# Retuning of engine assignment and issue order across the step kernel: weight splits, head-0 rope, cross-attention steps, gate outputs, and the down-projection and final-norm tail

A Trainium2 kernel in Tile, reviewed for correctness before it was run.

## The reference

~~~python
import jax, jax.numpy as jnp
from jax import lax
import numpy as np
D_MODEL = 1024
BATCH = 1
SEQ = 1024
DEPTH = 1
DEC_BATCH = 8
DEC_SEQ = 4
PAST_LEN = 8192
PAGE_SIZE = 128
RET_HEADS = 4
RET_DK = D_MODEL // 8
RET_DV = 2 * RET_DK
RET_QK = RET_HEADS * RET_DK
RET_V = RET_HEADS * RET_DV
RET_CHUNK = 128
ROPE_BASE = 10000.0
SG_GROUPS = 4
SG_GW = D_MODEL // 8
SG_W = SG_GROUPS * SG_GW
SG_CHUNK = 128
X_HEADS = 4
X_DH = D_MODEL // 8
X_W = X_HEADS * X_DH
MEM_LEN = 256
N_BRANCH = 3
D_FF = 2816
CONV_W = 3
EPS = 1e-6
IN_WIDTHS = (RET_QK, RET_QK, RET_V, RET_V, SG_W, SG_W, X_W, N_BRANCH * D_MODEL)
IN_COLS = sum(IN_WIDTHS)
kernel_name = "retention_sgu_memxattn_convffn_step"
F32 = jnp.float32
def _rmsnorm(x, g):
    xf = x.astype(F32)
    y = xf * lax.rsqrt(jnp.mean(xf * xf, axis=-1, keepdims=True) + EPS)
    return (y * g.astype(F32)).astype(x.dtype)
def _stdnorm(xf):
    mu = jnp.mean(xf, axis=-1, keepdims=True)
    var = jnp.mean(jnp.square(xf - mu), axis=-1, keepdims=True)
    return (xf - mu) * lax.rsqrt(var + EPS)
def _rope(x, pos):
    d = x.shape[-1]
    inv = ROPE_BASE ** (-jnp.arange(0, d, 2, dtype=F32) / d)
    ang = pos.astype(F32)[:, None] * inv[None, :]
    cos = jnp.cos(ang)[None, :, None, :]
    sin = jnp.sin(ang)[None, :, None, :]
    x1, x2 = x[..., : d // 2], x[..., d // 2:]
    return jnp.concatenate([x1 * cos - x2 * sin, x1 * sin + x2 * cos], axis=-1)
def _retention_chunk(S, qkv, lg):
    q, k, v = qkv
    C = q.shape[1]
    n = jnp.arange(C, dtype=F32)
    diff = n[:, None] - n[None, :]
    causal = diff >= 0
    dmat = jnp.where(causal[None], jnp.exp(jnp.where(causal, diff, 0.0)[None] * lg[:, None, None]), 0.0)
    scores = jnp.einsum('bchd,bshd->bhcs', q, k) * dmat[None]
    inner = jnp.einsum('bhcs,bshe->bche', scores, v)
    q_decay = jnp.exp((n + 1.0)[:, None] * lg[None, :])
    cross = jnp.einsum('bchd,bhde->bche', q, S) * q_decay[None, :, :, None]
    k_decay = jnp.exp((C - 1.0 - n)[:, None] * lg[None, :])
    S_new = jnp.exp(C * lg)[None, :, None, None] * S + jnp.einsum('bchd,bche->bhde', k * k_decay[None, :, :, None], v)
    return S_new, inner + cross
def _retention_branch(q, k, v, g, pos, S0, gn_g, chunk):
    B, L = q.shape[:2]
    lg = jnp.log1p(-jnp.exp2(-5.0 - jnp.arange(RET_HEADS, dtype=F32)))
    qh = _rope(q.astype(F32).reshape(B, L, RET_HEADS, RET_DK), pos)
    kh = _rope(k.astype(F32).reshape(B, L, RET_HEADS, RET_DK), pos) * (RET_DK ** -0.5)
    vh = v.astype(F32).reshape(B, L, RET_HEADS, RET_DV)
    nc = L // chunk
    to_chunks = lambda t: jnp.swapaxes(t.reshape(B, nc, chunk, *t.shape[2:]), 0, 1)
    S_fin, o = lax.scan(lambda S, c: _retention_chunk(S, c, lg), S0.astype(F32),
                        (to_chunks(qh), to_chunks(kh), to_chunks(vh)))
    o = jnp.swapaxes(o, 0, 1).reshape(B, L, RET_HEADS, RET_DV)
    o = _stdnorm(o) * gn_g.astype(F32)
    out = jax.nn.silu(g.astype(F32)) * o.reshape(B, L, RET_V)
    return out.astype(q.dtype), S_fin
def _sgu_branch(u, v, ln_g, ws, bs):
    B, L, _ = u.shape
    C = min(SG_CHUNK, L)
    nc = L // C
    vn = _stdnorm(v.astype(F32)) * ln_g.astype(F32)
    vg = vn.reshape(B, nc, C, SG_GROUPS, SG_GW)
    w = jnp.tril(ws[:, :C, :C].astype(F32))
    bias = jnp.swapaxes(bs[:, :C].astype(F32), 0, 1)
    mixed = jnp.einsum('gts,bnsgc->bntgc', w, vg) + bias[None, None, :, :, None]
    out = u.astype(F32) * mixed.reshape(B, L, SG_W)
    return out.astype(u.dtype), vn.astype(u.dtype)
def _mem_kv(mem, g, w):
    B, M, _ = mem.shape
    kv = _rmsnorm(mem, g) @ w
    k, v = jnp.split(kv, 2, axis=-1)
    return k.reshape(B, M, X_HEADS, X_DH), v.reshape(B, M, X_HEADS, X_DH)
def _xattn(q, mk, mv):
    B, L, _ = q.shape
    qh = q.astype(F32).reshape(B, L, X_HEADS, X_DH)
    s = jnp.einsum('blhd,bmhd->bhlm', qh, mk.astype(F32)) * (X_DH ** -0.5)
    p = jax.nn.softmax(s, axis=-1)
    o = jnp.einsum('bhlm,bmhd->blhd', p, mv.astype(F32))
    return o.reshape(B, L, X_W).astype(q.dtype)
def _mixer_block(x, pos, S0, mk, mv, norm_g, w_in, b_gate, ret_gn_g, sg_ln_g, sg_ws, sg_bs,
                 w_br_ret, w_br_sg, w_br_x, w_o, ret_chunk):
    B, L, _ = x.shape
    h = _rmsnorm(x, norm_g)
    p = h @ w_in
    cuts = np.cumsum(IN_WIDTHS)[:-1].tolist()
    q, k, v, g, su, sv, xq, gt = jnp.split(p, cuts, axis=-1)
    o_ret, S_new = _retention_branch(q, k, v, g, pos, S0, ret_gn_g, ret_chunk)
    o_sg, v_rows = _sgu_branch(jax.nn.gelu(su), jax.nn.gelu(sv), sg_ln_g, sg_ws, sg_bs)
    o_x = _xattn(xq, mk, mv)
    g_ret, g_sg, g_x = jnp.split(jax.nn.sigmoid(gt + b_gate), N_BRANCH, axis=-1)
    merged = g_ret * (o_ret @ w_br_ret) + g_sg * (o_sg @ w_br_sg) + g_x * (o_x @ w_br_x)
    return x + merged @ w_o, S_new, v_rows
def _ffn_block(x, prev, norm_g, w_up, conv_w, conv_b, w_down):
    L = x.shape[1]
    z = _rmsnorm(x, norm_g) @ w_up
    zp = jnp.concatenate([prev.astype(z.dtype), z], axis=1)
    zc = conv_b + sum(conv_w[j] * zp[:, j:j + L] for j in range(CONV_W))
    a, b = jnp.split(zc, 2, axis=-1)
    return x + (jax.nn.gelu(a) * b) @ w_down, zp[:, L:]
def setup_inputs(seed: int = 0) -> dict:
    key = jax.random.key(seed)
    ks = jax.random.split(key, 32)
    nrm = lambda i, shape, s: jax.random.normal(ks[i], shape, F32) * s
    return {
        "x_prompt": nrm(0, (BATCH, SEQ, D_MODEL), 1.0),
        "x_sample": nrm(1, (DEC_BATCH, DEC_SEQ, D_MODEL), 1.0),
        "mem_prompt": nrm(2, (BATCH, MEM_LEN, D_MODEL), 1.0),
        "state_ret": nrm(3, (DEPTH, DEC_BATCH, RET_HEADS, RET_DK, RET_DV), 0.1),
        "state_conv": nrm(4, (DEPTH, DEC_BATCH, CONV_W - 1, 2 * D_FF), 1.0),
        "cache_mem_k": nrm(5, (DEPTH, DEC_BATCH, MEM_LEN, X_HEADS, X_DH), 1.0),
        "cache_mem_v": nrm(6, (DEPTH, DEC_BATCH, MEM_LEN, X_HEADS, X_DH), 1.0),
        "norm_mix_g": 1.0 + nrm(7, (DEPTH, D_MODEL), 0.02),
        "w_in": nrm(8, (DEPTH, D_MODEL, IN_COLS), D_MODEL ** -0.5),
        "b_gate": nrm(9, (DEPTH, N_BRANCH * D_MODEL), 0.01),
        "ret_gn_g": 1.0 + nrm(10, (DEPTH, RET_HEADS, RET_DV), 0.02),
        "sg_ln_g": 1.0 + nrm(11, (DEPTH, SG_W), 0.02),
        "sg_ws": nrm(12, (DEPTH, SG_GROUPS, SG_CHUNK, SG_CHUNK), SG_CHUNK ** -0.5),
        "sg_bs": 1.0 + nrm(13, (DEPTH, SG_GROUPS, SG_CHUNK), 0.01),
        "mem_norm_g": 1.0 + nrm(14, (DEPTH, D_MODEL), 0.02),
        "w_mem_kv": nrm(15, (DEPTH, D_MODEL, 2 * X_W), D_MODEL ** -0.5),
        "w_br_ret": nrm(16, (DEPTH, RET_V, D_MODEL), RET_V ** -0.5),
        "w_br_sg": nrm(17, (DEPTH, SG_W, D_MODEL), SG_W ** -0.5),
        "w_br_x": nrm(18, (DEPTH, X_W, D_MODEL), X_W ** -0.5),
        "w_o": nrm(19, (DEPTH, D_MODEL, D_MODEL), D_MODEL ** -0.5),
        "norm_ffn_g": 1.0 + nrm(20, (DEPTH, D_MODEL), 0.02),
        "w_up": nrm(21, (DEPTH, D_MODEL, 2 * D_FF), D_MODEL ** -0.5),
        "conv_w": nrm(22, (DEPTH, CONV_W, 2 * D_FF), CONV_W ** -0.5),
        "conv_b": nrm(23, (DEPTH, 2 * D_FF), 0.01),
        "w_down": nrm(24, (DEPTH, D_FF, D_MODEL), D_FF ** -0.5),
        "norm_final_g": 1.0 + nrm(25, (D_MODEL,), 0.02),
    }
def reference(x_prompt, x_sample, mem_prompt, state_ret, state_conv, cache_mem_k, cache_mem_v,
              norm_mix_g, w_in, b_gate, ret_gn_g, sg_ln_g, sg_ws, sg_bs, mem_norm_g, w_mem_kv,
              w_br_ret, w_br_sg, w_br_x, w_o, norm_ffn_g, w_up, conv_w, conv_b, w_down, norm_final_g):
    Bp, Lp, _ = x_prompt.shape
    Bs, Ls, _ = x_sample.shape
    pos_p = jnp.arange(Lp, dtype=jnp.int32)
    pos_s = PAST_LEN + jnp.arange(Ls, dtype=jnp.int32)
    xp, xs = x_prompt, x_sample
    ret_p, conv_p, mk_p_l, mv_p_l, ret_s, conv_s, sgv_s = [], [], [], [], [], [], []
    for l in range(DEPTH):
        mk_p, mv_p = _mem_kv(mem_prompt, mem_norm_g[l], w_mem_kv[l])
        S0 = jnp.zeros((Bp, RET_HEADS, RET_DK, RET_DV), F32)
        xp, Sp, _ = _mixer_block(xp, pos_p, S0, mk_p, mv_p, norm_mix_g[l], w_in[l], b_gate[l],
                                 ret_gn_g[l], sg_ln_g[l], sg_ws[l], sg_bs[l], w_br_ret[l],
                                 w_br_sg[l], w_br_x[l], w_o[l], min(RET_CHUNK, Lp))
        c0 = jnp.zeros((Bp, CONV_W - 1, 2 * D_FF), xp.dtype)
        xp, cp = _ffn_block(xp, c0, norm_ffn_g[l], w_up[l], conv_w[l], conv_b[l], w_down[l])
        xs, Ss, vs = _mixer_block(xs, pos_s, state_ret[l], cache_mem_k[l], cache_mem_v[l],
                                  norm_mix_g[l], w_in[l], b_gate[l], ret_gn_g[l], sg_ln_g[l],
                                  sg_ws[l], sg_bs[l], w_br_ret[l], w_br_sg[l], w_br_x[l], w_o[l], Ls)
        xs, cs = _ffn_block(xs, state_conv[l], norm_ffn_g[l], w_up[l], conv_w[l], conv_b[l], w_down[l])
        ret_p.append(Sp.astype(x_prompt.dtype))
        conv_p.append(cp)
        mk_p_l.append(mk_p)
        mv_p_l.append(mv_p)
        ret_s.append(Ss.astype(x_sample.dtype))
        conv_s.append(cs)
        sgv_s.append(vs)
    y_prompt = _rmsnorm(xp, norm_final_g)
    y_sample = _rmsnorm(xs, norm_final_g)
    return (y_prompt, y_sample, jnp.stack(ret_p), jnp.stack(conv_p), jnp.stack(mk_p_l),
            jnp.stack(mv_p_l), jnp.stack(ret_s), jnp.stack(conv_s), jnp.stack(sgv_s))
_first_inputs = setup_inputs
def setup_inputs(seed=0):
    import zlib
    import numpy as np
    out = dict(_first_inputs(seed))
    spreads = {}
    factors = {'b_gate': 8.0,
     'ret_gn_g': 8.0,
     'sg_ln_g': 2.778,
     'sg_bs': 8.0,
     'mem_norm_g': 2.884,
     'norm_ffn_g': 2.883,
     'conv_b': 7.955,
     'norm_final_g': 2.804}
    for name, (base, spread) in spreads.items():
        noise = np.random.default_rng([zlib.crc32(name.encode()), seed]).standard_normal(out[name].shape)
        drawn = base * np.exp(spread * noise) if base else spread * noise
        out[name] = __import__('jax').numpy.asarray(drawn.astype(out[name].dtype))
    for name, factor in factors.items():
        out[name] = (out[name] * factor).astype(out[name].dtype)
    return out
_narrow_inputs = setup_inputs
def setup_inputs(seed=0):
    out = dict(_narrow_inputs(seed))
    wider = {'cache_mem_k': 4.81,
     'cache_mem_v': 3.77,
     'ret_gn_g': 3.99,
     'sg_ln_g': 3.12,
     'sg_bs': 6.82,
     'mem_norm_g': 3.24,
     'norm_final_g': 3.15}
    for name, times in wider.items():
        mean = out[name].mean()
        out[name] = (mean + times * (out[name] - mean)).astype(out[name].dtype)
    return out
_drawn_inputs = setup_inputs
def setup_inputs(seed=0):
    import zlib
    import numpy as np
    out = dict(_drawn_inputs(seed))
    spreads = {}
    factors = {}
    for name, (base, spread) in spreads.items():
        noise = np.random.default_rng([zlib.crc32(name.encode()), seed]).standard_normal(out[name].shape)
        drawn = base * np.exp(spread * noise) if base else spread * noise
        out[name] = __import__('jax').numpy.asarray(drawn.astype(out[name].dtype))
    for name, factor in factors.items():
        out[name] = (out[name] * factor).astype(out[name].dtype)
    return out
~~~

## The kernel before

This version passed the check below.

Parts that the change does not touch are left out, as marked.

~~~python
from collections import deque
from contextlib import ExitStack
import concourse.bass as bass
import concourse.tile as tile
from concourse import mybir
from concourse._compat import with_exitstack
F32 = mybir.dt.float32
F32R = mybir.dt.float32r
AF = mybir.ActivationFunctionType
ALU = mybir.AluOpType
AX = mybir.AxisListType
P = 128
D = 1024
TP = 1024
NSAMP = 32
T = TP + NSAMP
CH = ((0, 384), (384, 384), (768, 288))
H = 4
DK = 128
DV = 256
MEM = 256
NUP = 44
NFF = 22
EPS = 1e-6
THREE = ((0, 0), (0, 1), (1, 0))
NSLOT = 40
VNM, VMN, VBG, VGN, VNF, VFN = 0, 8, 16, 40, 48, 56
NV = 64
VCW, VCB = 16 * NUP, 19 * NUP
NHC = VCB + NUP
CDM, CQM, CDS, CKD, CEQ, CKS, CES, CKM, CED = 0, 128, 384, 512, 516, 520, 524, 528, 536
NC_ = 540
def slab_order():
# ... lines 34 to 37 left out
    o += [("su", 2), ("vm", 0, 0), ("vm", 0, 1), ("su", 3), ("vm", 1, 0), ("vm", 1, 1)]
    o += [("sv", 0, 0), ("sv", 0, 1), ("xq", 0), ("sv", 1, 0), ("sv", 1, 1)]
    o += [("xq", m) for m in range(1, 4)]
    o += [("gb", m) for m in range(8)]
    o += [("gc", m) for m in range(8)]
    o += [("ga", m) for m in range(8)]
    o += [("bs", j) for j in range(4)]
    o += [("bx", j) for j in range(4)]
    o += [("br", m) for m in range(8)]
    o += [("wo", m, s) for s in range(2) for m in range(8)]
    for j in range(NFF):
        o += [("up", j), ("up", NFF + j)]
    o += [("dn", j) for j in range(NFF)]
    return o
SLABS = slab_order()
GATE0, GATE1 = SLABS.index(("gc", 2)), SLABS.index(("bs", 0))
FAST0, FAST1 = SLABS.index(("up", 1)), SLABS.index(("dn", 0))
PAIRS = {j: (("up", j), ("up", NFF + j)) for j in range(1, NFF)}
NG = 100
GKEYS = [("gc", m) for m in range(2, 8)] + [("ga", m) for m in range(8)]
PAIRS.update({NG + i: (GKEYS[2 * i], GKEYS[2 * i + 1]) for i in range(len(GKEYS) // 2)})
HW, QW = 528, 264
HA, HB = 248, 280
LO_DVE = [k for i, k in enumerate(SLABS) if k[0] in ("km", "vm") and i % 2] + [("sv", 0, 0), ("sv", 0, 1)]
@with_exitstack
def step_kernel(ctx: ExitStack, tc: tile.TileContext, xT, memT, wslab, cst, ident_d, rope, vec, sgc, sgm, sgs,
                sret, kc, vc, hist, yT, sretp, cstate, ckT, cv, srets, sgv):
    nc = tc.nc
    cp = ctx.enter_context(tc.tile_pool(name="cp", bufs=1))
    wp = ctx.enter_context(tc.tile_pool(name="wp", bufs=1))
    sp = ctx.enter_context(tc.tile_pool(name="sp", bufs=1))
    app = ctx.enter_context(tc.tile_pool(name="app", bufs=2, space=bass.MemoryType.PSUM))
    pctx = ctx.enter_context(ExitStack())
    mpp = pctx.enter_context(tc.tile_pool(name="mpp", bufs=2, space=bass.MemoryType.PSUM))
    dp = ctx.enter_context(tc.tile_pool(name="dp", bufs=1, space=bass.MemoryType.DRAM))
    def slot(name, dt=F32, shape=None):
        return sp.tile(shape or [P, T], dt, tag="S", name=name, bufs=NSLOT)
    def small(name, shape, bufs=2):
        return cp.tile(shape, F32, tag=name, name=name, bufs=bufs)
    def mp():
        return mpp.tile([P, 3, 512], F32, tag="mp", name="mp")
    def ap():
        return app.tile([P, 512], F32, tag="ap", name="ap")
    def dma(out, in_):
        nc.sync.dma_start(out=out, in_=in_)
    def mm(out, l, r, start=True, stop=True):
# ... lines 84 to 86 left out
    def vtt(out, a, b, op):
        nc.vector.tensor_tensor(out=out, in0=a, in1=b, op=op)
    def ptt(out, a, b, op):
        nc.gpsimd.tensor_tensor(out=out, in0=a, in1=b, op=op)
    def stt(out, a, s, b, op0, op1):
# ... lines 92 to 99 left out
    def w_dma():
        i = wst["d"]
        if i < wst["end"] and i - wst["p"] < 2:
            t = wp.tile([P, 1024], F32, tag="wr", name="wr", bufs=2)
# ... lines 104 to 106 left out
    def w_prep():
# ... lines 108 to 111 left out
        if wst["max"] == 3:
            hi = wp.tile([P, 1024], F32R, tag="wh", name="wh", bufs=3)
            lo = wp.tile([P, 1024], F32R, tag="wl", name="wl", bufs=3)
        else:
            hi, lo = slot("whs", F32R, [P, 1024]), slot("wls", F32R, [P, 1024])
        nc.scalar.copy(out=hi, in_=raw)
        (vtt if SLABS[i] in LO_DVE else ptt)(lo, raw, f(hi), ALU.subtract)
        hil[SLABS[i]] = (hi, lo)
        wst["p"] += 1
# ... lines 121 to 130 left out
    def w_ahead():
        if wst["live"] < wst["max"] and wst["p"] < wst["end"]:
            w_prep()
    gens, side = deque(), deque()
    rate = [0.0, 0.0]
    def step():
        while gens:
# ... lines 138 to 143 left out
    wait = []
    def later(n, fn):
        wait.append([n, fn])
    def hook(w=1.0):
        for e in wait:
            e[0] -= 1
        while wait and wait[0][0] <= 0:
            wait.pop(0)[1]()
        if side:
            (side.popleft() or int)()
        rate[1] += rate[0] * w
        while rate[1] >= 1.0:
            rate[1] -= 1.0
            step()
    def drain():
        while step():
            pass
    def fm2(ka, kb, ops, order):
        ps = (mp(), mp())
        ws = [[x.rearrange("p (k c) -> p k c", c=P) for x in w_get(key)] for key in (ka, kb)]
        for e in order:
# ... lines 165 to 172 left out
            for x, y in [(t, c) for c in chunks for t in terms] if k == 0 else [(t, c) for t in terms for c in chunks]:
                (i, (a, r)), (c, (c0, w)) = x, y
                mm(ps[u][:, c, 0:w], a[:, k, :], r[:, c0:c0 + w], start=(k == 0 and i == 0),
                   stop=(k == 7 and i == 2))
            if e in ((0, 5), (1, 5)):
                w_ahead()
# ... lines 179 to 181 left out
    def fm(key, ops, kbase=0, free=True):
# ... lines 183 to 185 left out
        ps = mp()
        n = len(ops)
        for k in range(n):
            rh, rl = ops[k]
            for i, (a, r) in enumerate(((hv, rh), (hv, rl), (lv, rh))):
                for c, (c0, w) in enumerate(CH):
                    mm(ps[:, c, 0:w], a[:, kbase + k, :], r[:, c0:c0 + w],
                       start=(k == 0 and i == 0), stop=(k == n - 1 and i == 2))
            if k == 0 or k == 3:
                w_ahead()
# ... lines 196 to 199 left out
    def tm(keys, ops, evac, xsum):
        ws = [w_get(k) for k in keys]
        wv = [(a.rearrange("p (k c) -> p k c", c=256), b.rearrange("p (k c) -> p k c", c=256)) for a, b in ws]
        for g in range(3):
            ps = mp()
            for s in range(2):
                wh, wl = wv[s]
                for t in range(3 * g, 3 * g + 3):
# ... lines 208 to 222 left out
                    if t < 8:
                        hook()
                if g == 0 and s == 1:
                    w_ahead()
            for j in range(3):
# ... lines 228 to 234 left out
        for k in keys:
            w_free(k)
    def split(src, name, sub=ptt):
        shape = list(src.shape)
        hi = slot(name + "h", F32R, shape)
# ... lines 240 to 254 left out
    def rstd_cols(src, w, dst, s3, fine=False, slow=False):
# ... lines 256 to 261 left out
        a = ap()[:, 0:w]
        mm(a, ones, hi, stop=False)
        mm(a, ones, lo, start=False)
        t = slot("rn")
        rstd_sum(a, dst, t[:, 0:w])
# ... lines 267 to 270 left out
    def rstd_all(src):
# ... lines 272 to 278 left out
        for c0, w in CH:
            a = ap()[:, 0:w]
            mm(a, ones, hi[:, c0:c0 + w], stop=False)
            mm(a, ones, lo[:, c0:c0 + w], start=False)
            rstd_sum(a, rst[:, c0:c0 + w], ms[:, c0:c0 + w])
            yield
# ... lines 285 to 289 left out
    with tc.manual_schedule():
        vecs = cp.tile([P, NV], F32, name="vecs")
        ident = cp.tile([P, P], F32, name="ident")
        ones = cp.tile([P, P], F32R, name="ones")
        epst = cp.tile([P, 1], F32, name="epst")
        nhalf = cp.tile([P, 9], F32, name="nhalf")
        rst = cp.tile([P, T], F32, name="rst")
        rtok = cp.tile([P, 9], F32, name="rtok")
        xs = cp.tile([P, 512], F32R, name="xs")
        xr = [slot("xr") for _ in range(8)]
        raw = [wp.tile([P, 1024], F32, tag="wr", name="wr", bufs=2) for _ in range(2)]
        first = [[wp.tile([P, 1024], F32R, tag=x, name=x, bufs=3) for x in ("wh", "wl")] for _ in range(2)]
# ... lines 302 to 314 left out
        cB = slot("cB")
        nc.vector.memset(f(ones), 1.0)
        nc.vector.memset(nhalf, -0.5)
        warm = cp.tile([P, 9], F32, name="warm")
# ... lines 319 to 355 left out
        YA, YB = 14, 3
# ... lines 357 to 384 left out
                for i in range(2):
                    nc.gpsimd.tensor_copy(xs[:, 64 * k + 32 * i:64 * k + 32 * i + 32], f(hops[k][i][:, TP:T]))
            vtt(early["q"], early["q"], rst, ALU.mult)
            yield
            vtt(early["k"], early["k"], rst, ALU.mult)
            yield
            vtt(cosT, cosT, rst, ALU.mult)
            yield
            vtt(sinT, sinT, rst, ALU.mult)
            yield
        early = {}
        gens.append(xnorm())
        def rope_evac(ps, name):
            sw = slot("sw")
            out = slot(name)
            for o, i, c in zip(seg(out), psv(ps), seg(cosT)):
                vtt(o, i, c, ALU.mult)
            for (a, b) in ((0, 64), (64, 0)):
                for o, i in zip(seg(sw), psv(ps)):
                    nc.scalar.copy(out=o[a:a + 64], in_=i[b:b + 64])
            ptt(sw, sw, sinT, ALU.mult)
            later(4, lambda: vtt(out, out, sw, ALU.add))
            return out
        def silu_evac(ps):
            th = slot("th")
            out = slot("silu")
            scaled(out, ps)
            act(th, out, AF.Tanh, scale=0.5)
            later(3, lambda: stt(out, th, 1.0, out, ALU.add, ALU.mult))
            return out
        gam = [1.0 - 2.0 ** (-5 - h) for h in range(H)]
        outq = []
        def retention(h, qt, kt, silu, V, st, s3, s0, s0s):
            V8 = lambda n, x=0: V[x][n // 4][:, (n % 4) * 256:(n % 4) * 256 + 256]
            ot = [slot("ort"), slot("ort")]
            onb = (cB[:, NC_:NC_ + 2 * DV], st[:, 0:2 * DV])
            rts = {}
            S = [None]
            qs = qt[:, TP:T]
            ks = kt[:, TP:T]
            qm = st[:, 0:256].rearrange("p (b t) -> p b t", b=8)
            kdm = [None]
            fast = h < H - 1
# ... lines 428 to 433 left out
            def norm_rows(src, dst, M, eps):
# ... lines 435 to 441 left out
                if copied:
                    nc.scalar.copy(out=dst, in_=src)
                ptt(rs[0:M], mv[0:M, 1:2], eps, ALU.add)
                ptt(rs[0:M], rs[0:M], nhalf[0:M, 0:1], ALU.pow)
                defer.append(lambda: nc.vector.tensor_scalar(out=dst, in0=dst, scalar1=mv[0:M, 0:1], scalar2=rs[0:M],
                                                             op0=ALU.subtract, op1=ALU.mult))
# ... lines 448 to 469 left out
            def B(n):
# ... lines 471 to 474 left out
                for o in range(2):
                    for j, (x, y) in enumerate(terms):
                        c0 = i * 512 + 256 * x + o * P
                        mm(a[:, o * 256:(o + 1) * 256], rt[:, c0:c0 + P], V8(n, y), start=(j == 0),
                           stop=(j == len(terms) - 1 and (o == 0 or n == 0)))
                if n:
                    mm(a[:, 256:512], qt[:, n * P:(n + 1) * P], S[0], start=False)
# ... lines 482 to 499 left out
            def SA():
# ... lines 501 to 508 left out
                vtt(s3[64:96, 256:416], st[64:96, 768:928], f(s3[64:96, 256:416]), ALU.subtract)
                ptt(kdm[0][0:96], f(s3[0:96, 288:416]).unsqueeze(1).to_broadcast([96, 8, P]),
                    cB[0:96, CKM:CKM + 8].unsqueeze(2).to_broadcast([96, 8, P]), ALU.mult)
                if not fast:
# ... lines 513 to 542 left out
            def SB(i):
# ... lines 544 to 549 left out
                if i % 2:
                    later(2, lambda: dma(srets[h, :, 4 * (i // 2):4 * (i // 2) + 4, :], t))
            def SD():
                a = ap()
# ... lines 554 to 566 left out
            fin_s = S[0]
            later(4, lambda: dma(sretp[h], fin_s))
            later(4, lambda: dma(scr[2 * h], ot[0]))
            later(4, lambda: dma(scr[2 * h + 1], ot[1]))
        mops = []
        mss = []
        scr = [dp.tile([P, T], F32, name=f"scr{i}") for i in range(16)]
        scx = [dp.tile([P, T], F32, name=f"scx{i}") for i in range(8)]
# ... lines 575 to 600 left out
        for h in range(H):
# ... lines 602 to 621 left out
            V = [[slot("V", F32R if fast else F32) for _ in range(2)] for _ in range(2 if fast else 1)]
# ... lines 623 to 673 left out
        mrs = cp.tile([P, 2], F32, name="mrs")
# ... lines 675 to 762 left out
        lmv = cp.tile([P, 9, 2], F32, name="lmv")
        lrs = cp.tile([P, 9], F32, name="lrs")
        def ln_row(t):
            M = P if t < 8 else 32
# ... lines 767 to 776 left out
        def sgu():
# ... lines 778 to 798 left out
            for g in range(4):
                ptt(su[g][:, TP:T], su[g][:, TP:T], t[:, g * 32:g * 32 + 32], ALU.mult)
                later(4, lambda g=g: dma(scr[8 + g], su[g]))
            yield
        xq = []
        kcl, vcl = {}, {}
        def kc_load(h):
# ... lines 806 to 814 left out
        ksl, qsl = {}, {}
        def QS(h):
            if h < len(xq) and h not in qsl:
                qsl[h] = split(xq[h], "xq", vtt)
                xq[h] = None
        def KS(h, i):
            if h < H:
                ksl.setdefault(h, {})[i] = split(kcl[h][i], "kc")
        def xattn(h):
            KT, VM = ktv
            QS(h)
            kcs = kcl.pop(h)
            vcs = vcl.pop(h)
# ... lines 828 to 866 left out
            def XB(p):
# ... lines 868 to 875 left out
                vtt(t[:, 512:1024], a, f(t)[:, 0:512], ALU.subtract)
            def XC(p):
                a = ap()
                for half in range(2):
                    for j, (x, y) in enumerate(THREE):
                        c0 = 512 * y + half * 256
                        mm(a[:, 0:256], VM[x][:, half * 512 + h * P:half * 512 + (h + 1) * P], pt[p][:, c0:c0 + 256],
                           start=(half == 0 and j == 0), stop=(half == 1 and j == 2))
                nc.vector.tensor_copy(ox[:, p * 256:(p + 1) * 256], a[:, 0:256])
                pt.pop(p)
# ... lines 886 to 905 left out
            def YB():
# ... lines 907 to 913 left out
                for half in range(2):
                    for j in range(2):
                        (ptt if j else vtt)(pm3[:, half, :, j, :],
                                            f(phl[:, half, j, :]).unsqueeze(1).to_broadcast([P, 8, 32]), qmask, ALU.mult)
            yc = [None]
            def YC(i):
# ... lines 920 to 923 left out
                for b in range(4 * i, 4 * i + 4):
                    for half in range(2):
                        j = 2 * (b % 4) + half
                        n = 2 * b + half
                        if n:
                            mm(o[0:32], pm3[:, half, b, 0, :], vl[:, j, :], start=False, stop=False)
                        mm(o[0:64], pm3[:, half, b].rearrange("p a t -> p (a t)"), vh[:, j, :], start=(n == 0),
                           stop=(n == 15))
                        if n == 0:
                            mm(o[0:32], pm3[:, 0, 0, 0, :], vl[:, 0, :], start=False, stop=False)
                if i == 1:
                    vc_load(h + 1)
                    d = ys[0:32, 256:384]
                    nc.scalar.copy(out=d, in_=o[32:64])
                    vtt(d, o[0:32], d, ALU.add)
            def YD():
                a = ap()
                nc.tensor.transpose(a[:, 0:32], ys[0:32, 256:384], ident[0:32, 0:32])
                nc.vector.tensor_copy(ox[:, TP:T], a[:, 0:32])
            for fn, *a in ((XA, 0), (YA, 0), (XA, 1), (YA, 1), (XB, 0), (VS, 0), (XB, 1), (XC, 0), (VS, 1), (XA, 2), (YB,),
                           (XC, 1), (XB, 2), (XA, 3), (YC, 0), (XC, 2), (KS, h + 1, 0), (XB, 3), (YC, 1),
                           (KS, h + 1, 1), (XC, 3), (QS, h + 1), (YD,)):
                while defer:
                    defer.pop(0)()
                fn(*a)
                if fn not in (VS, KS, QS):
                    yield
            later(4, lambda: dma(scr[12 + h], ox))
        def reload(idx, dst):
            raw = {}
            for j in range(2):
                raw[j] = slot("opr")
                dma(raw[j], scr[idx[j]])
            for j in range(len(idx)):
                yield
                dst.append(split(raw.pop(j), "op"))
                if j + 2 < len(idx):
                    raw[j + 2] = slot("opr")
                    dma(raw[j + 2], scr[idx[j + 2]])
        scale = float(DK) ** -0.5
        def sv_unit(fh):
            def sv_evac(t, o):
                act(vt(t)[:, fh * 256:(fh + 1) * 256], o, AF.Gelu_apprx_tanh,
# ... lines 967 to 970 left out
        def xq_unit(m):
            ps = fm(("xq", m), hops)
            t = slot("xq")
            for o, i, r in zip(seg(t), psv(ps), seg(rst)):
                stt(o, i, scale, r, ALU.mult, ALU.mult)
            xq.append(t)
        rate[0] = 1.0
        sv_unit(0)
        xq_unit(0)
# ... lines 980 to 982 left out
        sv_unit(1)
        later(4, lambda: dma(sgv, sgS[0:32, 512:1024]))
        rate[0] = 1.05
        gens.append(sgu())
        def first_keys():
            for i in range(2):
                KS(0, i)
                yield
                yield
# ... lines 992 to 996 left out
        X = {}
        def x_split(name, k, src, sub):
            while len(X.setdefault(name, [])) <= k // 2:
                X[name].append((slot("xh", F32R), slot("xl", F32R)))
            hi, lo = xop(name, k)
# ... lines 1002 to 1010 left out
        def f_dma(j):
            if j in PAIRS:
                fraw[j] = [wp.tile([P, 1024], F32, tag="wr", name="wr", bufs=2) for _ in range(2)]
                for t, key in zip(fraw[j], PAIRS[j]):
                    dma(t, wslab[SLABS.index(key)])
        def f_parts(j, names, src, own=False, sub=ptt):
            if own:
                hi, lo = slot("fh", F32R, [P, 1024]), slot("fl", F32R, [P, 1024])
            else:
                hi = wp.tile([P, 1024], F32R, tag="wh", name="wh", bufs=3)
                lo = wp.tile([P, 1024], F32R, tag="wl", name="wl", bufs=3)
# ... lines 1022 to 1027 left out
        fsum = {}
        def f_sums(j, sub, sub34=ptt):
            a11, a12, a21, a22 = f_quads(j)
            fsum[j] = (slot("fs"), slot("fs"))
# ... lines 1032 to 1034 left out
            return lambda: (sub34(s3, a11, a21, ALU.subtract), sub34(s4, a12, s2, ALU.subtract))
        def f_prep0(j, own=False, sub=ptt):
            fw[j] = {}
            f_parts(j, ("a11", "a12"), fraw[j][0], own, sub)
        def f_prep1(j, own=False, sub=ptt):
            f_parts(j, ("s2", "s3"), fsum[j][0][:, 0:1024], own, sub)
        def f_prep2(j, own=False, sub=ptt):
            f_parts(j, ("s1", "s4"), fsum[j][1][:, 0:1024], own, sub)
        def f_prep3(j, sub=ptt):
            a22 = f_quads(j)[3]
            t = slot("f22", F32R)
# ... lines 1046 to 1051 left out
        def prod(w, name, ps=None, start=True, stop=True, tick=None, cutlast=True):
            if ps is None:
                ps = bpp.tile([P, 2, 512], F32, tag="bp", name="bp", bufs=3)
            ch = ((0, 0, HA), (1, HA, HB)) if cutlast and name in ("B12", "B22", "T1") else ((0, 0, QW), (1, QW, QW))
            wh, wl = [x.rearrange("p (k c) -> p k c", c=P) for x in w]
            for k in range(4):
                xh, xl = xop(name, k)
                for i, (a, r) in enumerate(((wh, xh), (wh, xl), (wl, xh))):
                    for q, c0, n in ch:
                        mm(ps[:, q, 0:n], a[:, k, :], r[:, c0:c0 + n], start=(start and k == 0 and i == 0),
                           stop=(stop and k == 3 and i == 2))
                if tick:
                    tick()
# ... lines 1065 to 1074 left out
        sg = [[dp.tile([P, T], F32, name=f"sg{b}{m}") for m in range(8)] for b in range(3)]
        BR = {"ga": 0, "gb": 1, "gc": 2}
        def gate_out(t, key):
            br, m = BR[key[0]], key[1]
            act(t, t, AF.Tanh, scale=0.5, bias=vecs[:, VBG + 8 * br + m:VBG + 8 * br + m + 1])
            later(3, lambda: dma(sg[br][m], t))
        def gate(key):
            ps = fm(key, hops)
            t = slot("th")
# ... lines 1084 to 1086 left out
        def g_load():
            hg.append(slot("hx"))
            dma(hg[-1], xT[len(hg) - 1])
        def g_scale(k):
            stt(hg[k], hg[k], vecs[:, VNM + k:VNM + k + 1], rst, ALU.mult, ALU.mult)
# ... lines 1092 to 1096 left out
        def g2(k):
            if k % 2 == 0:
                gt.append(slot("t2"))
            vtt(gt[k // 2][:, (k % 2) * HW:(k % 2 + 1) * HW], gh(k + 4, 1), gh(k, 0), ALU.subtract)
        g2v = lambda k: gt[k // 2][:, (k % 2) * HW:(k % 2 + 1) * HW]
        def g3(k):
            vtt(gh(k, 1), gh(k + 4, 1), gh(k, 1), ALU.subtract)
        def g4(k):
            vtt(gh(k + 4, 0), gh(k + 4, 0), g2v(k), ALU.subtract)
        B22s = lambda k: x_split("B22", k, gh(k + 4, 1), vtt)
        G2s = lambda k: x_split("T2", k, g2v(k), vtt)
        G1s = lambda k: x_split("T1", k, gh(k, 0), vtt)
        G3s = lambda k: x_split("T3", k, gh(k, 1), vtt)
        G4s = lambda k: x_split("T4", k, gh(k + 4, 0), vtt)
        both = lambda fn, k: lambda: (fn(k), fn(k + 1))
        gsum = []
        for m in range(8):
            if m == 6:
                side.extend([g_load] * 8)
            if m == 7:
                side.extend([lambda k=k: g_scale(k) for k in range(8)])
            gate(("gb", m))()
        drain()
        rate[0] = 0.0
        side.extend([lambda: f_dma(NG), lambda: G0s(0), both(G0s, 1), lambda: f_prep0(NG), both(G0s, 3), both(G0s, 5),
                     lambda: G0s(7), lambda: gsum.append(f_sums(NG, vtt, vtt))])
        gate(("gc", 0))()
        side.extend([lambda: gsum[0](), lambda: f_prep2(NG, sub=vtt), both(g1, 0), both(g1, 2),
                     lambda: f_prep3(NG, sub=vtt), both(g2, 0), both(g2, 2)])
        out1 = [gate(("gc", 1))]
        pctx.close()
        bpp = pctx.enter_context(tc.tile_pool(name="bpp", bufs=3, space=bass.MemoryType.PSUM))
        todo = deque([
            both(B22s, 0), both(B22s, 2), both(G2s, 0), both(G2s, 2), out1[0], lambda: f_prep1(NG, sub=vtt),
            both(g3, 0), both(g3, 2), both(G3s, 0), both(G3s, 2), None, both(G1s, 0), both(G1s, 2), both(g4, 0),
            both(g4, 2), None, both(G4s, 0), both(G4s, 2)])
        def do():
            for e in wait:
                e[0] -= 1
            while wait and wait[0][0] <= 0:
                wait.pop(0)[1]()
            if todo:
                (todo.popleft() or int)()
# ... lines 1140 to 1142 left out
        def g_get(lst, br, n):
            while len(lst) < min(n, 8):
                lst.append(slot("th"))
                dma(lst[-1], sg[br][len(lst) - 1])
        for j in range(NG, NG + len(GKEYS) // 2):
            ka, kb = PAIRS[j]
            first, last = j == NG, j + 1 not in PAIRS
# ... lines 1150 to 1189 left out
            if nxt:
                f_prep1(j + 1, sub=vtt if first else ptt)
            else:
                next(bg)
# ... lines 1194 to 1212 left out
        mpp = pctx.enter_context(tc.tile_pool(name="mpp3", bufs=2, space=bass.MemoryType.PSUM))
# ... lines 1214 to 1247 left out
        for m in range(8):
# ... lines 1249 to 1252 left out
            for half in range(2):
                t = slot("mg", F32R)
                src = acc[m][:, half * HW:(half + 1) * HW]
                nc.scalar.copy(out=t[:, 0:HW], in_=src)
                ptt(t[:, HW:2 * HW], src, f(t)[:, 0:HW], ALU.subtract)
                mops[half].append(t)
        x2c = []
# ... lines 1260 to 1344 left out
        bpp = pctx.enter_context(tc.tile_pool(name="bpp2", bufs=3, space=bass.MemoryType.PSUM))
# ... lines 1346 to 1367 left out
        sca = [dp.tile([P, T], F32, name=f"sca{i}") for i in range(NFF)]
# ... lines 1369 to 1391 left out
        def ticks():
            for e in wait:
                e[0] -= 1
            while wait and wait[0][0] <= 0:
                wait.pop(0)[1]()
        h = hs
        B1 = lambda k: ("B12", "B22")[k // 4]
        A = lambda k: (h_scale(k, 1), x_split(B1(k), k % 4, h(k, 1), None))
        L = lambda k, sub: x_low(B1(k), k % 4, h(k, 1), sub)
# ... lines 1401 to 1439 left out
        for half in range(2):
            pss = [None, None]
            for s, r in ((0, 0), (1, 0), (0, 1), (1, 1)) if half == 0 else ((0, 0), (0, 1), (1, 0), (1, 1)):
                pss[r] = prod([x[:, 512 * s:512 * s + 512] for x in wab[r]], f"B{s + 1}{half + 1}", pss[r], s == 0, s == 1,
                              do)
                if s:
                    z_put(pss[r], half, *z0[r])
                    if half:
                        w_free(("up", NFF * r))
        rate[0] = 0.0
        x2t = []
        oraw = {}
        acts = {}
        def x2_load(ms):
            for m in ms:
                x2t.append(slot("x2"))
                dma(x2t[m], scx[m])
        def a_load(j):
            if j < NFF:
                oraw[j] = slot("opr")
                dma(oraw[j], sca[j])
        def a_split(j):
            if j < NFF:
                acts[j] = split(oraw.pop(j), "ac", vtt if j == NFF - 1 else ptt)
        pa, pb = conv
        d = fw.pop(1)
# ... lines 1466 to 1473 left out
        put(prod(d["s2"], "T2", tick=do), r, p1)
        f_sums(2, ptt)()
        pa.first()
        pa.tap(1)
# ... lines 1478 to 1514 left out
        for j in range(2, NFF):
# ... lines 1516 to 1525 left out
            if last:
                wst.update(d=FAST1, p=FAST1, live=0, end=len(SLABS), max=6)
                first_dn = first_down()
            put(prod(d["a11"], "B11"), p1)
# ... lines 1530 to 1570 left out
            n = prod(d["a22"], "T4")
            z_put(n, 0, *zb, u3)
            ticks()
        def last_conv():
            pa, pb = conv
            pb.first()
            pa.tap(1)
            yield
            pa.tap(0)
            pa.gelu()
            yield
            pb.tap(1)
            yield
            pb.tap(0)
            yield
            conv_end(NFF - 1, pa, pb)
            yield
        next(first_dn)
        pctx.close()
        mpp = pctx.enter_context(tc.tile_pool(name="mpp2", bufs=2, space=bass.MemoryType.PSUM))
        gens.append(last_conv())
        rate[0] = 1.0
        def dn_get(g):
            ws = []
            for j in (2 * g, 2 * g + 1):
                hi, lo = w_get(("dn", j))
                ws.append((hi.rearrange("p (k c) -> p k c", c=P), lo.rearrange("p (k c) -> p k c", c=P)))
            return ws
        def terms(g, ws):
            r = []
            for x in range(2):
                ah, al = acts[2 * g + x]
                r += [(ws[x][0], ah), (ws[x][1], ah), (ws[x][0], al)]
            return r
        def dn_free(g):
            for j in (2 * g, 2 * g + 1):
                w_free(("dn", j))
                del acts[j]
        def down(g):
            ws = dn_get(g)
            tr = terms(g, ws)
            for m in range(8):
                ps = mp()
                for i, (a, r) in enumerate(tr):
                    for c, (c0, w) in enumerate(CH):
                        mm(ps[:, c, 0:w], a[:, m, :], r[:, c0:c0 + w], start=(i == 0), stop=(i == 5))
                for o, i in zip(seg(x2t[m]), psv(ps)):
                    vtt(o, o, i, ALU.add)
                if m in (1, 3, 5):
                    w_ahead()
                if m in (2, 4):
                    a_split(2 * g + m // 2 + 1)
                    a_load(2 * g + m // 2 + 3)
                hook()
            dn_free(g)
        G = NFF // 2
        FG = 2
        for g in range(G - FG):
            down(g)
        for j in range(NFF - 2 * FG + 2, NFF):
            a_split(j)
        ssf = slot("ssf")
        rsy = slot("rsy")
        sy3 = slot("sy3", F32R)
        FCH = ((0, 512), (512, 288), (800, 256))
        def fin(c):
            c0, w = FCH[c]
            r = rsy[:, c0:c0 + w]
            yield
            yield from rstd_cols(ssf[:, c0:c0 + w], w, r, sy3, fine=True)
            for m in range(0, 8, 2):
                y = slot("y", shape=[P, 2, 512])
                for i in range(2):
                    ptt(y[:, i, 0:w], x2t[m + i][:, c0:c0 + w], r, ALU.mult)
                later(2, lambda m=m, y=y: dma(yT[m:m + 2, :, c0:c0 + w].rearrange("m p t -> p m t"), y[:, :, 0:w]))
                yield
        def fin_last(sqs):
            c0, w = FCH[2]
            r = rsy[:, c0:c0 + w]
            a = ap()[:, 0:w]
            mm(a, ones, sy3[:, 0:w], stop=False)
            mm(a, ones, sy3[:, w:2 * w], start=False, stop=False)
            for i in range(2):
                mm(a, f(ones), sqs[i], start=False, stop=(i == 1))
            t = slot("rn")
            rstd_sum(a, r, t[:, 0:w])
            x = lambda m: x2t[m][:, c0:c0 + w]
            g = lambda m: vecs[:, VFN + m:VFN + m + 1]
            for m in (3, 7):
                act(x(m), x(m), scale=g(m))
            newton(r, t[:, 0:w], t[:, w:2 * w])
            for m in range(0, 8, 2):
                y = slot("y", shape=[P, 2, 512])
                for i in range(2):
                    if m + i in (3, 7):
                        ptt(y[:, i, 0:w], x(m + i), r, ALU.mult)
                    else:
                        stt(y[:, i, 0:w], x(m + i), g(m + i), r, ALU.mult, ALU.mult)
                dma(yT[m:m + 2, :, c0:c0 + w].rearrange("m p t -> p m t"), y[:, :, 0:w])
        trs = []
        last_sq = []
        def fin_evac(c, us, pss):
            c0, w = FCH[c]
            sl = slice(c0, c0 + w)
            sqs = {}
            for m in us:
                vtt(x2t[m][:, sl], x2t[m][:, sl], pss[m], ALU.add)
            for m in us:
                sqs[m] = ssf[:, sl] if m == 0 else slot("sq")[:, 0:w]
                act(sqs[m], x2t[m][:, sl], AF.Square)
            for m in us:
                if c == 2 and m > 5:
                    last_sq.append(sqs[m])
                elif m:
                    vtt(ssf[:, sl], ssf[:, sl], sqs[m], ALU.add)
            if c == 2 and us[-1] == 5:
                nc.scalar.copy(out=sy3[:, 0:w], in_=ssf[:, sl])
                vtt(sy3[:, w:2 * w], ssf[:, sl], f(sy3[:, 0:w]), ALU.subtract)
            for m in us:
                if c < 2:
                    act(x2t[m][:, sl], x2t[m][:, sl], scale=vecs[:, VFN + m:VFN + m + 1])
        rate[0] = 1.0
        for c, (c0, w) in enumerate(FCH):
            for ms in ((range(0, 6), (6, 7)) if c == 0 else (range(0, 3), range(3, 6), (6, 7))):
                pss = {}
                for m in ms:
                    if m % 3 == 0:
                        ps = mp()
                    pss[m] = ps[:, m % 3, 0:w]
                if c == 2 and 7 in pss:
                    pss[7] = ap()[:, 0:w]
                for x in range(FG):
                    if c == 0 and m == 5:
                        while wst["p"] < len(SLABS):
                            w_prep()
                        if x == FG - 1:
                            drain()
                            act(warm, vecs[:, 0:9], AF.Abs_reciprocal_sqrt)
                            dma(cstate, coll)
                        trs.append(terms(G - FG + x, dn_get(G - FG + x)))
                    early_m = tuple(ms)[0:3] if c == 0 and x == FG - 1 and len(ms) == 6 else ()
                    for m in early_m:
                        for i, (a, r) in enumerate(trs[x][0:5]):
                            mm(pss[m], a[:, m, :], r[:, c0:c0 + w], start=False, stop=False)
                    for m in ms:
                        for i, (a, r) in enumerate(trs[x]):
                            if m not in early_m or i == 5:
                                mm(pss[m], a[:, m, :], r[:, c0:c0 + w], start=(x == 0 and i == 0),
                                   stop=(x == FG - 1 and i == 5))
                        if x == FG - 1:
                            if m % 3 == 2 or m == 7 or (m == 6 and c == 2):
                                fin_evac(c, [u for u in ms if m - m % 3 <= u <= m and (c < 2 or m < 7 or u == 7)], pss)
                            if c:
                                hook()
# ... lines 1725 to 1761 left out
def _layout(np, i):
# ... lines 1763 to 1765 left out
    A = {}
    A["xT"] = x.T.reshape(8, P, T)
    A["memT"] = a["mem_prompt"][0].T.reshape(8, P, MEM).transpose(1, 0, 2)
    w_in, mkv = g("w_in"), g("w_mem_kv")
    col = {"q": 0, "k": 512, "v": 1024, "g": 2048, "su": 3072, "sv": 3584, "xq": 4096,
           "ga": 4608, "gb": 5632, "gc": 6656}
    S = np.empty((len(SLABS), P, 1024), np.float32)
    def ktile(w, rows, cols):
        return w[rows[0]:rows[1], cols[0]:cols[1]].reshape(-1, P, cols[1] - cols[0]).transpose(1, 0, 2).reshape(P, -1)
    for n, key in enumerate(SLABS):
# ... lines 1776 to 1791 left out
        elif t == "br":
            S[n] = ktile(g("w_br_ret"), full, c128)
        elif t == "wo":
            S[n] = ktile(g("w_o"), full, c128)
        elif t == "up":
# ... lines 1797 to 1808 left out
    A["sgc"] = np.concatenate([one(bs), one(np.tile(bs[:, None, 0:4], (1, 8, 1))),
                               ws.transpose(2, 0, 1).reshape(P, 512), one(g("sg_ln_g"))], 1)
    A["sgs"] = np.tile(ws[:, 0:4, 0:4].transpose(2, 0, 1)[None, :, :, None, :], (8, 1, 1, 8, 1)).reshape(32, P)
# ... lines 1812 to 1818 left out
_INS = ["xT", "memT", "wslab", "cst", "ident", "rope", "vec", "sgc", "sgm", "sgs", "sret", "kc", "vc", "hist"]
_OUTS = [("yT", (8, P, T)), ("sretp", (H, DK, DV)), ("cstate", (P, NUP, 18)), ("ckT", (P, H, MEM)),
         ("cv", (P, 2, 512)), ("srets", (H, DK, 8, DV)), ("sgv", (32, 512))]
def build(shapes):
    import concourse.bacc as _bacc
    nc = _bacc.Bacc("TRN2", target_bir_lowering=False, num_devices=1)
    args = [nc.dram_tensor(f"in_{n}", shapes[n], F32, kind="ExternalInput").ap() for n in _INS]
    args += [nc.dram_tensor(f"out_{n}", s, F32, kind="ExternalOutput").ap() for n, s in _OUTS]
# ... lines 1827 to 1829 left out
def kernel(**inputs):
    import numpy as np
    from concourse.bass_utils import run_bass_kernel_spmd as _run
    A = _layout(np, inputs)
# ... lines 1834 to 1839 left out
    C = np.ascontiguousarray
# ... lines 1841 to 1849 left out
~~~

## The change

The change rebalances work between Pool and DVE and moves deferred work so that in-order queues wait less. More low-part weight subtractions go to DVE, the head-0 rope addition and the `gb` gate activations are issued some hooks later, and the next head's query split comes earlier. In the tail, the last convolution is spread over more hooks, and the final norm of the second column chunk starts later. The last chunk freezes its partial sum of squares after three row tiles and lets TensorE add the other five squares directly.

~~~diff
--- before.py
+++ after.py
@@ -58,8 +58,10 @@
 PAIRS.update({NG + i: (GKEYS[2 * i], GKEYS[2 * i + 1]) for i in range(len(GKEYS) // 2)})
 HW, QW = 528, 264
 HA, HB = 248, 280
 LO_DVE = [k for i, k in enumerate(SLABS) if k[0] in ("km", "vm") and i % 2] + [("sv", 0, 0), ("sv", 0, 1)]
+LO_DVE += [("wo", m, 1) for m in range(8)]
+LO_DVE += [("xq", 2), ("xq", 3), ("g", 0), ("g", 1), ("v", 0, 0)]
 @with_exitstack
 def step_kernel(ctx: ExitStack, tc: tile.TileContext, xT, memT, wslab, cst, ident_d, rope, vec, sgc, sgm, sgs,
                 sret, kc, vc, hist, yT, sretp, cstate, ckT, cv, srets, sgv):
     nc = tc.nc
@@ -402,9 +404,9 @@
             for (a, b) in ((0, 64), (64, 0)):
                 for o, i in zip(seg(sw), psv(ps)):
                     nc.scalar.copy(out=o[a:a + 64], in_=i[b:b + 64])
             ptt(sw, sw, sinT, ALU.mult)
-            later(4, lambda: vtt(out, out, sw, ALU.add))
+            later(4 if h else 7, lambda: vtt(out, out, sw, ALU.add))
             return out
         def silu_evac(ps):
             th = slot("th")
             out = slot("silu")
@@ -941,9 +943,9 @@
                 nc.tensor.transpose(a[:, 0:32], ys[0:32, 256:384], ident[0:32, 0:32])
                 nc.vector.tensor_copy(ox[:, TP:T], a[:, 0:32])
             for fn, *a in ((XA, 0), (YA, 0), (XA, 1), (YA, 1), (XB, 0), (VS, 0), (XB, 1), (XC, 0), (VS, 1), (XA, 2), (YB,),
                            (XC, 1), (XB, 2), (XA, 3), (YC, 0), (XC, 2), (KS, h + 1, 0), (XB, 3), (YC, 1),
-                           (KS, h + 1, 1), (XC, 3), (QS, h + 1), (YD,)):
+                           (QS, h + 1), (KS, h + 1, 1), (XC, 3), (YD,)):
                 while defer:
                     defer.pop(0)()
                 fn(*a)
                 if fn not in (VS, KS, QS):
@@ -1114,9 +1116,9 @@
             if m == 6:
                 side.extend([g_load] * 8)
             if m == 7:
                 side.extend([lambda k=k: g_scale(k) for k in range(8)])
-            gate(("gb", m))()
+            later(2, gate(("gb", m)))
         drain()
         rate[0] = 0.0
         side.extend([lambda: f_dma(NG), lambda: G0s(0), both(G0s, 1), lambda: f_prep0(NG), both(G0s, 3), both(G0s, 5),
                      lambda: G0s(7), lambda: gsum.append(f_sums(NG, vtt, vtt))])
@@ -1588,9 +1590,9 @@
         next(first_dn)
         pctx.close()
         mpp = pctx.enter_context(tc.tile_pool(name="mpp2", bufs=2, space=bass.MemoryType.PSUM))
         gens.append(last_conv())
-        rate[0] = 1.0
+        rate[0] = 0.5
         def dn_get(g):
             ws = []
             for j in (2 * g, 2 * g + 1):
                 hi, lo = w_get(("dn", j))
@@ -1635,24 +1637,25 @@
         FCH = ((0, 512), (512, 288), (800, 256))
         def fin(c):
             c0, w = FCH[c]
             r = rsy[:, c0:c0 + w]
-            yield
+            for _ in range(3 if c else 1):
+                yield
             yield from rstd_cols(ssf[:, c0:c0 + w], w, r, sy3, fine=True)
             for m in range(0, 8, 2):
                 y = slot("y", shape=[P, 2, 512])
                 for i in range(2):
-                    ptt(y[:, i, 0:w], x2t[m + i][:, c0:c0 + w], r, ALU.mult)
+                    (vtt if c == 0 and m < 4 else ptt)(y[:, i, 0:w], x2t[m + i][:, c0:c0 + w], r, ALU.mult)
                 later(2, lambda m=m, y=y: dma(yT[m:m + 2, :, c0:c0 + w].rearrange("m p t -> p m t"), y[:, :, 0:w]))
                 yield
         def fin_last(sqs):
             c0, w = FCH[2]
             r = rsy[:, c0:c0 + w]
             a = ap()[:, 0:w]
             mm(a, ones, sy3[:, 0:w], stop=False)
             mm(a, ones, sy3[:, w:2 * w], start=False, stop=False)
-            for i in range(2):
-                mm(a, f(ones), sqs[i], start=False, stop=(i == 1))
+            for i in range(len(sqs)):
+                mm(a, f(ones), sqs[i], start=False, stop=(i == len(sqs) - 1))
             t = slot("rn")
             rstd_sum(a, r, t[:, 0:w])
             x = lambda m: x2t[m][:, c0:c0 + w]
             g = lambda m: vecs[:, VFN + m:VFN + m + 1]
@@ -1678,13 +1681,13 @@
             for m in us:
                 sqs[m] = ssf[:, sl] if m == 0 else slot("sq")[:, 0:w]
                 act(sqs[m], x2t[m][:, sl], AF.Square)
             for m in us:
-                if c == 2 and m > 5:
+                if c == 2 and m > 2:
                     last_sq.append(sqs[m])
                 elif m:
                     vtt(ssf[:, sl], ssf[:, sl], sqs[m], ALU.add)
-            if c == 2 and us[-1] == 5:
+            if c == 2 and us[-1] == 2:
                 nc.scalar.copy(out=sy3[:, 0:w], in_=ssf[:, sl])
                 vtt(sy3[:, w:2 * w], ssf[:, sl], f(sy3[:, 0:w]), ALU.subtract)
             for m in us:
                 if c < 2:
~~~

## The check

The check is the build for the chip, then a run in the instruction-level simulator with its race detector on. The run must end, and the outputs must be finite and agree with the reference within bounds. The ways it can end:

A. it passes
B. a data race: two accesses to the same memory (SBUF, PSUM or DRAM) that nothing orders, a PSUM bank conflict among them
C. a semaphore race: a wait that different increments can meet, or an increment or clear that is not ordered with a wait and can change what the wait sees
D. deadlock or hang: instructions wait on each other for ever, whether the build finds the cycle, the simulator stops, or the run times out
E. NaN or inf turns up in an output or on the way
F. wrong values: finite, but they differ from the reference by more than the check allows
G. a read of memory that was never written or still holds another tile's data, or an access out of bounds
H. the build refuses the kernel: no space, an operand or instruction that the hardware rules do not allow, or a check of the builder such as low-precision accumulation
I. the chip stops the program with an error

## The review, before the run

The order of traced instructions decides what each read sees. Tile adds the waits for the accesses that it sees, so moving this work cannot create an unordered access. It can change which write comes last before a read, or how many slots are live.

**Final norm, `sy3`: the place that deserves the least trust.** One tile, `sy3 = slot("sy3", F32R)`, serves two users.
- `fin(c)` passes it to `rstd_cols(..., sy3, fine=True)`. By all visible use, that writes the hi/lo halves of `ssf` there and feeds them to the two `ones` matmuls.
- For chunk 2, `fin_evac` writes `sy3[:, 0:w]` and `sy3[:, w:2*w]`, and `fin_last` reads them at the end.

Before the change, `fin(1)` had one leading yield. Chunk 2 runs one `hook()` per `m` on the last `x`, at rate 1.0. So `fin(1)` entered `rstd_cols` at the second hook (m=1). The chunk-2 write came inside `fin_evac` at m=5, after five hooks, so chunk 1 had finished with `sy3`.

After the change both sides move towards each other.
- The chunk-2 write now fires on `us[-1] == 2`, after the hooks of m=0 and m=1 only.
- `fin(1)` now yields three times, so `rstd_cols` starts on its fourth step, the hook of m=3.

The traced order becomes: chunk 2 writes `sy3`, chunk 1 overwrites it, and `fin_last` reads it. If `fin(0)` still has steps left, `fin(1)` only starts later.

With w=256, `fin_last` would read columns 0:256 of chunk 1's 288-wide hi part. Its second operand, 256:512, is 32 leftover hi columns followed by lo columns. Chunk 1's sum covers all eight row tiles, and `last_sq` adds five more from chunk 2. The sum is near 13/8 of the right size and belongs to other tokens, so the scale is about 0.78 of the right one. Columns 800 to 1055 of `yT` would be finite and wrong, including all 32 sample tokens. Dependency tracking orders these accesses correctly but cannot restore the lost value.

Only hooks or a drain in the omitted lines after `if c: hook()` could rescue this. The extra yields would serve little purpose if a drain stood there.

**Head-0 rope.** `later(4 if h else 7, ...)` delays `out += sw`. `xnorm` later multiplies `early["q"]` and `early["k"]` by `rst`, and the addition must come first, otherwise `sw` stays unscaled. The hidden yields of `xnorm` decide this, so it is a second route to wrong values. `h` must also be bound by the head loop before the first call, which the use of `early` suggests.

**Gate outputs.** `later(2, gate(("gb", m)))` still runs the matmuls at once and passes a callable. Tanh runs at hook 2 and its DMA at hook 5, inside the next eight-hook `fm`. The last one flushes during `gc 0`. One slot lives two hooks longer beside the `g_load` DMAs. By estimate the pool of 40 is enough, with 16 operand slots and up to 8 `hx` slots by then.

**Cross-attention order.** `QS(h+1)` before `KS(h+1, 1)` raises the local slot peak by one, before the `hx` loads. A missing `xq` is skipped and retried at the start of the next head.

**Rate 0.5.** `last_conv` reaches `conv_end` on its fifth step, near hook 10. The load of `sca[21]` comes at g=8, m=4, near hook 69. The rate returns to 1.0 before the final loop, and `drain()` precedes `dma(cstate, coll)`.

**`LO_DVE`.** The same fp32 subtraction runs on another engine with full-tile operands. This is safe.

**`fin_last` accumulation.** The start and stop flags cover `len(sqs)` = 5 matmuls correctly. Five live `sq` slots fit by then.

**y on DVE for chunk 0.** The operands and the arithmetic are the same. This is safe.

Chances: A 23%, B 1%, C 1%, D 4%, E 1%, F 65%, G 2%, H 3%, I 0%.
Forecast: F

## The result

The version gave wrong values.

~~~text
output 0 (1, 1024, 1024): relative error 1.149e-01 (under 2e-2 is asked for); farthest at (0, 827, 955): -7.402017116546631 for -12.635079383850098
output 1 (8, 4, 1024): relative error 2.854e-01 (under 2e-2 is asked for); farthest at (4, 0, 691): -7.119694232940674 for -12.002031326293945
output 2 (1, 1, 4, 128, 256): relative error 7.193e-06 (under 2e-2 is asked for); farthest at (0, 0, 3, 2, 52): -1.1666820049285889 for -1.1668727397918701
output 3 (1, 1, 2, 5632): relative error 1.392e-06 (under 2e-2 is asked for); farthest at (0, 0, 0, 5477): 0.5214180946350098 for 0.5214328765869141
output 4 (1, 1, 256, 4, 128): relative error 4.381e-07 (under 2e-2 is asked for); farthest at (0, 0, 86, 0, 108): 2.3977391719818115 for 2.3977296352386475
output 5 (1, 1, 256, 4, 128): relative error 4.384e-07 (under 2e-2 is asked for); farthest at (0, 0, 49, 2, 86): -6.293654441833496 for -6.293644905090332
output 6 (1, 8, 4, 128, 256): relative error 5.505e-05 (under 2e-2 is asked for); farthest at (0, 3, 1, 2, 235): -0.42393770813941956 for -0.4235025942325592
output 7 (1, 8, 2, 5632): relative error 2.430e-05 (under 2e-2 is asked for); farthest at (0, 5, 1, 3272): 7.44927978515625 for 7.448858261108398
output 8 (1, 8, 4, 512): relative error 6.031e-07 (under 2e-2 is asked for); farthest at (0, 4, 0, 372): 7.819701671600342 for 7.819718837738037
~~~

## The repair

A later version passed the same check. Against the failing version:

~~~diff
--- before.py
+++ after.py
@@ -1627,38 +1627,38 @@
             dn_free(g)
         G = NFF // 2
         FG = 2
         for g in range(G - FG):
             down(g)
         for j in range(NFF - 2 * FG + 2, NFF):
             a_split(j)
         ssf = slot("ssf")
         rsy = slot("rsy")
-        sy3 = slot("sy3", F32R)
+        sy3, sy4 = slot("sy3", F32R), slot("sy4", F32R)
         FCH = ((0, 512), (512, 288), (800, 256))
         def fin(c):
             c0, w = FCH[c]
             r = rsy[:, c0:c0 + w]
             for _ in range(3 if c else 1):
                 yield
             yield from rstd_cols(ssf[:, c0:c0 + w], w, r, sy3, fine=True)
             for m in range(0, 8, 2):
                 y = slot("y", shape=[P, 2, 512])
                 for i in range(2):
                     (vtt if c == 0 and m < 4 else ptt)(y[:, i, 0:w], x2t[m + i][:, c0:c0 + w], r, ALU.mult)
                 later(2, lambda m=m, y=y: dma(yT[m:m + 2, :, c0:c0 + w].rearrange("m p t -> p m t"), y[:, :, 0:w]))
                 yield
         def fin_last(sqs):
             c0, w = FCH[2]
             r = rsy[:, c0:c0 + w]
             a = ap()[:, 0:w]
-            mm(a, ones, sy3[:, 0:w], stop=False)
-            mm(a, ones, sy3[:, w:2 * w], start=False, stop=False)
+            mm(a, ones, sy4[:, 0:w], stop=False)
+            mm(a, ones, sy4[:, w:2 * w], start=False, stop=False)
             for i in range(len(sqs)):
                 mm(a, f(ones), sqs[i], start=False, stop=(i == len(sqs) - 1))
             t = slot("rn")
             rstd_sum(a, r, t[:, 0:w])
             x = lambda m: x2t[m][:, c0:c0 + w]
             g = lambda m: vecs[:, VFN + m:VFN + m + 1]
             for m in (3, 7):
                 act(x(m), x(m), scale=g(m))
             newton(r, t[:, 0:w], t[:, w:2 * w])
@@ -1681,20 +1681,20 @@
             for m in us:
                 sqs[m] = ssf[:, sl] if m == 0 else slot("sq")[:, 0:w]
                 act(sqs[m], x2t[m][:, sl], AF.Square)
             for m in us:
                 if c == 2 and m > 2:
                     last_sq.append(sqs[m])
                 elif m:
                     vtt(ssf[:, sl], ssf[:, sl], sqs[m], ALU.add)
             if c == 2 and us[-1] == 2:
-                nc.scalar.copy(out=sy3[:, 0:w], in_=ssf[:, sl])
-                vtt(sy3[:, w:2 * w], ssf[:, sl], f(sy3[:, 0:w]), ALU.subtract)
+                nc.scalar.copy(out=sy4[:, 0:w], in_=ssf[:, sl])
+                vtt(sy4[:, w:2 * w], ssf[:, sl], f(sy4[:, 0:w]), ALU.subtract)
             for m in us:
                 if c < 2:
                     act(x2t[m][:, sl], x2t[m][:, sl], scale=vecs[:, VFN + m:VFN + m + 1])
         rate[0] = 1.0
         for c, (c0, w) in enumerate(FCH):
             for ms in ((range(0, 6), (6, 7)) if c == 0 else (range(0, 3), range(3, 6), (6, 7))):
                 pss = {}
                 for m in ms:
                     if m % 3 == 0:
~~~

## Which parts matter

Each of these was run through the same check:

- only the part of the repair at lines 1636 to 1636 (from `sy3 = slot("sy3", F32R)`) of the failing version: gave wrong values, as before
- the repair without its part at lines 1654 to 1655 (from `mm(a, ones, sy3[:, 0:w], stop=False)`) of the failing version: gave wrong values, as before
- the repair without its part at lines 1690 to 1691 (from `nc.scalar.copy(out=sy3[:, 0:w], in_=ssf[:, sl])`) of the failing version: was refused by the build ("  line 1838, in kernel: nc = build({n: A[n].shape for n in _INS}) /   line 1830, in build: with tile.TileContext(nc) as tc:")

## Why

**The fault.** One tile, `sy3`, serves all three column chunks of the final norm, and the change reverses the order in which chunks 1 and 2 use it. Chunk 1 uses it in `yield from rstd_cols(ssf[:, c0:c0 + w], w, r, sy3, fine=True)`. Chunk 2 writes it in `fin_evac` with `nc.scalar.copy(out=sy3[:, 0:w], in_=ssf[:, sl])` and the subtraction below, and reads it in `fin_last`.

**Order of events in the c = 2 loop.** Each `m` on the last `x` ends with one `hook()`, and rate 1.0 gives one generator step per hook.
- Before, `fin(1)` had one leading yield and could enter `rstd_cols` at the hook of m=1. Chunk 2 wrote `sy3` at m=5. That version passed, so chunk 1 had finished with the tile.
- After, `if c == 2 and us[-1] == 2` makes chunk 2 write `sy3` at m=2, after only the hooks of m=0 and m=1. `range(3 if c else 1)` lets `fin(1)` enter `rstd_cols` on its fourth step, the hook of m=3 at the earliest.
- So chunk 2 writes, chunk 1 overwrites, and `fin_last` reads chunk 1's halves. Every access is ordered; the order itself is wrong, so no race is reported.

**The numbers.** Take chunk 1's hi at columns 0:288 and its lo at 288:576, as chunk 2 lays out its own. The lines of `rstd_cols` that fix this are left out.
- `sy3[:, 0:256]` gives a whole sum for another token.
- `sy3[:, 256:512]` gives 32 more hi columns, then lo columns.
- With tokens of equal size, columns 800 to 831 get 8+8+5 = 21 parts where 8 are due, a scale of sqrt(8/21) = 0.617. The other columns get 13 parts, a scale of 0.784.
- Over prompt tokens 800 to 1023, sqrt((32·0.383² + 192·0.216²)/1024) is about 0.115. The tool prints 1.149e-01, if its relative error is a ratio of norms.
- The farthest prompt value is at token 827, inside those 32 columns, with a ratio of 0.586.
- All 32 sample tokens lie in chunk 2. Their 2.854e-01 exceeds the equal-size estimate of 0.216, which would follow if their own sums are smaller than the prompt's. That is not shown.

**The repair.** It gives chunk 2 its own tile `sy4`. The write in `fin_evac` and both matmul operands in `fin_last` move to it, so chunk 1 cannot touch the value. This is a cure, not a silencing of the check: the two early and late points of the change stay, and the values become right.

The partial runs agree.
- The declaration alone gave wrong values.
- Without the change to the `fin_last` reads the values were wrong, since `sy3` still held chunk 1's data.
- Without the change to the writes the build refused. The printed text gives only the traceback; `sy4` read without any write is the likely reason.

**Not involved.** The `LO_DVE` entries, the head-0 rope delay, the `gb` gate delay, the `QS`/`KS` order, rate 0.5, the DVE products for chunk 0 and the five-square accumulation all remain in the passing version.

**Not settled.** It is not known whether the earlier write alone, or the three yields alone, would break the old sharing; neither was run.

## On a chip

Yes: a chip that obeys the traced order of the accesses to `sy3` would scale columns 800 to 1055 of `yT` by the wrong norm, with finite values and no error raised. This rests on the code and on the simulator's wrong outputs; no chip run is shown.

## The review in hindsight

The review was right in letter, lines and affected columns. The deciding step was to count hooks on both sides of the shared tile: the write "fires on `us[-1] == 2`, after the hooks of m=0 and m=1 only", and `rstd_cols` starts "on its fourth step, the hook of m=3".

One real flaw is in the arithmetic. The review noted that the second operand begins with "32 leftover hi columns followed by lo columns", but then gave "near 13/8" and "about 0.78" for the whole chunk. The first 32 columns receive two whole sums, so theirs is 21/8 and a scale near 0.62. The farthest prompt error, at token 827, lies in exactly that strip.

The rope delay was called "a second route to wrong values". It was not one: that line is unchanged in the version that passes.

## What to carry to other kernels

When one scratch tile serves two phases and a change moves either phase, list its writes and reads in traced order again, counting yields and hooks for each. Correct synchronisation keeps whatever order the code gives, so a swapped pair of writers can show up as wrong values with no race reported. When such a tile is split in two, move the writes and the reads together: here the new declaration alone, or without the moved reads, still gave wrong values.
